# A change to a kernel

A Trainium2 kernel in raw Bass. Each change is traced through the code before it is run; then its result is given, and at the end why.

## The inputs

From the reference program:

~~~python
D_MODEL = 2048
BATCH = 1
SEQ = 256
DEPTH = 1
BRANCH_WIDTH = 1024
N_BRANCH = 3
GLA_HEADS = 4
GLA_DK = 128
GLA_DV = 256
GLA_RANK = 16
GLA_TAU = 16.0
GLA_CHUNK = 64
SWA_Q_HEADS = 16
SWA_KV_HEADS = 2
SWA_HEAD_DIM = 64
SWA_WINDOW = 128
MOBA_HEADS = 8
MOBA_HEAD_DIM = 128
MOBA_BLOCK = 256
MOBA_TOPK = 3
MOBA_Q_CHUNK = 16
DEEPNORM_ALPHA = (2 * DEPTH) ** 0.25
DEEPNORM_BETA = (8 * DEPTH) ** -0.25
LN_EPS = 1e-5
RMS_EPS = 1e-6
IN_SPLITS = (
    GLA_HEADS * GLA_DK, GLA_HEADS * GLA_DK, GLA_HEADS * GLA_DV, GLA_RANK, BRANCH_WIDTH,
    SWA_Q_HEADS * SWA_HEAD_DIM, SWA_KV_HEADS * SWA_HEAD_DIM, SWA_KV_HEADS * SWA_HEAD_DIM, BRANCH_WIDTH,
    MOBA_HEADS * MOBA_HEAD_DIM, MOBA_HEADS * MOBA_HEAD_DIM, MOBA_HEADS * MOBA_HEAD_DIM, BRANCH_WIDTH,
    N_BRANCH * D_MODEL,
)
VALUE_SEGMENTS = (2, 7, 11)
D_IN = sum(IN_SPLITS)
_first_inputs = first_inputs
_narrow_inputs = first_inputs
MIX_WIDTH = D_MODEL
CONV_CH = MIX_WIDTH // 2
CONV_GROUPS = 8
CHUNK = 64
def setup_inputs(seed=0):
    out = dict(first_inputs(seed))
    for name, value in second_inputs(seed + 1).items():
        if name != "x":
            out[name + "_2"] = value
    for name, value in third_inputs(seed + 2).items():
        if name != "x":
            out[name + "_3"] = value
    return out
def setup_inputs(seed=0):
    import zlib
    import numpy as np
    out = dict(_drawn_inputs(seed))
    spreads = {}
    factors = {'swa_sinks': 3.647, 'b_i_3': 6.288}
    for name, (base, spread) in spreads.items():
        noise = np.random.default_rng([zlib.crc32(name.encode()), seed]).standard_normal(out[name].shape)
        drawn = base * np.exp(spread * noise) if base else spread * noise
        out[name] = __import__('jax').numpy.asarray(drawn.astype(out[name].dtype))
    for name, factor in factors.items():
        out[name] = (out[name] * factor).astype(out[name].dtype)
    return out
~~~

## The kernel

This version passes the check below. Parts that the changes do not touch are left out, as marked.

~~~python
import math
from contextlib import ExitStack, contextmanager
import concourse.bass as bass
from concourse import mybir
import numpy as np
F32 = mybir.dt.float32
F32R = mybir.dt.float32r
I32 = mybir.dt.int32
ALU = mybir.AluOpType
ACT = mybir.ActivationFunctionType
AX = mybir.AxisListType.X
ds = bass.ds
P = 128
S = 256
D = 2048
KT = D // P
CH = 2
TW = 512
RING = 4
AHEAD = RING - 1
NEG = -1.0e30
TAKEN = -3.0e38
ALPHA = 2.0 ** 0.25
LN_EPS, RMS_EPS = 1e-5, 1e-6
G_H, G_RANK, G_TAU = 4, 16, 16.0
BW = 1024
C_AQ, C_AV, C_ALR, C_AG = 0, 1024, 2048, 2064
C_BQ = C_AG + BW
C_BK = C_BQ + 1024
C_BV = C_BK + 128
C_BG = C_BV + 128
C_CQ = C_BG + BW
C_CV = C_CQ + 2048
C_CG = C_CV + 1024
C_MG = C_CG + BW
CONV_W, SHORT_W, GD_H = 31, 4, 8
D_FF2 = 5632
C_QKV2, C_Z2, C_BA2 = 2048, 5120, 6144
A_H, M_H, D_H = 6, 6, 4
C_VA = 1536
C_QI = 2304
C_KI = C_QI + 512
C_WI = C_KI + 64
C_QM = C_WI + 8
C_VM = C_QM + 1536
C_OM = C_VM + 768
C_IF = C_OM + 768
C_QC = C_IF + 12
C_VC = C_QC + 1024
TOPK = 64
D_FF3 = 8192
SHRINK = 2.0 ** -40
LARGE = 1.0e20
ROOT_MAX = math.sqrt(2.0 ** 128 / P) * SHRINK
R_DWW, R_DWB, R_CLG, R_CLB = 0, 31, 32, 33
R_SCW = 34
R_BM = R_SCW + SHORT_W * 3
R_GLAB = R_BM + 6
R_MNG, R_CNG, R_GLAG = R_GLAB + 1, R_GLAB + 2, R_GLAB + 3
R_CM = R_GLAG + 1
T_GDNW = 2
R_ALL = 64
MERGE = KT // CH + BW // P // CH
WIDTHS = {"alr": G_RANK, "bkv": 3 * P, "ba": 16, "va": 384, "kwi": P + 8, "vm": 384, "om": 384, "if": 12}
PIECES = {"bkv": 3, "kwi": 2}
class Count:
    def __init__(self):
        self.n, self.i, self.per = {}, None, {}
    def now(self, sem, k=0):
        v = self.n.get(sem, 0)
        self.n[sem] = v + k
        return v if self.i is None else v + self.i * self.per[sem]
    def next(self, sem, k=1):
        self.now(sem, k)
        return self.now(sem)
    @contextmanager
    def loop(self, eng, times, per):
        start = {s: self.n.get(s, 0) for s in per}
        with eng.Fori(0, times) as i:
            self.i, self.per = i, per
            yield i
        self.i, self.per = None, {}
        for s, k in per.items():
            assert self.n.get(s, 0) == start[s] + k, (s, self.n.get(s, 0) - start[s], k)
            self.n[s] = start[s] + times * k
class Section:
    def __init__(self, n, chunks, first, tiles, last):
        self.n, self.chunks, self.first, self.tiles, self.last = n, chunks, first, tuple(tiles), last
    def more(self, it):
        return it * (2 * self.chunks // RING)
    def chunk(self, u, c):
        return self.first + u * self.chunks + c
def plan_weights():
# ... lines 94 to 100 left out
    tiles, plan, widths, landed = [0, 0], {}, [], []
    for name, n in order:
        chunks = {"down2": D_FF2 // P // CH, "down3": D_FF3 // P // CH}.get(name, KT // CH)
        plan[name] = Section(n, chunks, len(widths), tiles, name == order[-1][0])
# ... lines 105 to 113 left out
    return plan, widths, landed
def tiles_of(eng, n, unroll=False, opens=False):
    pairs = n // 2
    alone = pairs if unroll else min(1, pairs) if opens else 0
    if pairs - alone == 1:
        alone = pairs
    for i in range(alone):
        yield 2 * i, 0, i
        yield 2 * i + 1, 1, i
    if alone < pairs:
        with eng.Fori(alone, pairs) as i:
            for u in (0, 1):
                yield 2 * i + u, u, i
    if n % 2:
        yield n - 1, 0, pairs
def build(nc, I, out):
    plan, widths, landed = plan_weights()
    ctx = ExitStack()
    with ctx:
        free = [-(-nc.sbuf_base // 32) * 32]
        def sb(name, shape, dt=F32, at=None):
            if at is None:
                at = free[0]
                free[0] += -(-4 * int(np.prod(shape[1:])) // 32) * 32
            return nc.alloc_sbuf_tensor_at(name, shape, dt, offset=at)
        def sem(name):
            return ctx.enter_context(nc.semaphore(name))
        ring = sb("ring", [P, RING, CH, TW])
        w_hi = sb("w_hi", [P, RING, CH, TW], F32R)
        w_lo = sb("w_lo", [P, RING, CH, TW], F32R)
# ... lines 144 to 149 left out
        ARENA = 20480
        arena_at = free[0]
        arena = sb("arena", [P, ARENA])
        def rounded(name, at, *shape):
            return sb(name, [P, *shape], F32R, arena_at + 4 * at)
# ... lines 155 to 166 left out
        colp = sb("colp", [P, 8, R_ALL])
# ... lines 168 to 171 left out
        ps = ctx.enter_context(nc.psum_tensor("ps", [P, 8, 512], F32))
        def area(at, *shape):
            n = int(np.prod(shape))
            assert at + n <= ARENA, (at, shape)
            v = arena[:, at:at + n]
            if len(shape) == 2:
                v = v.rearrange("p (a b) -> p a b", b=shape[1])
            elif len(shape) == 3:
                v = v.rearrange("p (a b c) -> p a b c", b=shape[1], c=shape[2])
            return v
        def cols(at, n):
            return small[:, at:at + n]
# ... lines 184 to 192 left out
        w_landed = [sem(f"w_landed{s}") for s in range(RING)]
        hi_ready = [sem(f"hi_ready{s}") for s in range(RING)]
        lo_ready = [sem(f"lo_ready{s}") for s in range(RING)]
        w_used = [sem(f"w_used{s}") for s in range(RING)]
        xh_ready, y_hi_ready, y_split = sem("xh_ready"), sem("y_hi_ready"), sem("y_split")
        narrow_ready, narrowT_ready, y_part = sem("narrow_ready"), sem("narrowT_ready"), sem("y_part")
        h_primed_hi, h_primed = sem("h_primed_hi"), sem("h_primed")
        tile_done = [sem(f"tile_done{u}") for u in range(2)]
        tile_free = [sem(f"tile_free{u}") for u in range(2)]
        x_landed = [sem(f"x_landed{c}") for c in range(4)]
        par_landed, ln_landed = sem("par_landed"), sem("ln_landed")
        out_written = sem("out_written")
        iotas, consts, ident_ready = sem("iotas"), sem("consts"), sem("ident_ready")
        dve_order, act_order, pool_order = sem("dve_order"), sem("act_order"), sem("pool_order")
        table_ready, tableT_ready, table_zeroed = sem("table_ready"), sem("tableT_ready"), sem("table_zeroed")
        xTp_ready, xTp_used = sem("xTp_ready"), sem("xTp_used")
        x_cols = sem("x_cols")
        var_ready, std_ready, rstd_ready = sem("var_ready"), sem("std_ready"), sem("rstd_ready")
        stage_over = sem("stage_over")
        gate_ready = sem("gate_ready")
        logits_ready, logits_used = sem("logits_ready"), sem("logits_used")
        max_ready, exp_done, probs_ready = sem("max_ready"), sem("exp_done"), sem("probs_ready")
        probsT_ready, probsT_out, o_ready, o_used = sem("probsT_ready"), sem("probsT_out"), sem("o_ready"), sem("o_used")
        sq_ready, ss_ready, root_ready = sem("sq_ready"), sem("ss_ready"), sem("root_ready")
        mm_ready, mm_used, vec_ready, act_ready = sem("mm_ready"), sem("mm_used"), sem("vec_ready"), sem("act_ready")
        fac_ready, fac_used = sem("fac_ready"), sem("fac_used")
        lam_landed, hid_ready = sem("lam_landed"), sem("hid_ready")
        conv_ready, silu_done = sem("conv_ready"), sem("silu_done")
        lm_ready, xp_ready, xs_ready, yp_ready, inv_ready = (sem(k) for k in (
            "lm_ready", "xp_ready", "xs_ready", "yp_ready", "inv_ready"))
        y1 = area(0, 24, S)
        mergedT = area(6144, KT, S)
        sig = ln_gb[:, 0, 0:4 * S].rearrange("p (a s) -> p a s", a=4)
        mtmp = ln_gb[:, 0, 4 * S:8 * S].rearrange("p (a s) -> p a s", a=4)
        a_qk, a_v, a_gate = area(6144, 8, S), area(8192, 2, BW), area(10240, 8, S)
        a_b, a_e = area(12288, 4, S), area(13312, 2, 4, S)
        a_qe = area(15360, 2, 4, S)
        a_ke = area(17408, 2, 4, S)
        a_sq, a_rn = area(13312, 8, S), area(15360, 4, S)
        a_at = ln_gb[:, 0, 0:4 * 384].rearrange("p (h n) -> p h n", h=4)
        s_q, s_kd, s_v, s_gate = area(6144, 8, S), area(8192, 2, S), area(10240, 2, P), area(12288, 8, S)
        m_qk, m_v, m_gate = area(6144, 16, S), area(10240, 2, BW), area(12288, 8, S)
        AT1 = 14336
        y2 = area(0, KT, S)
        c_qkv, c_z = area(4096, 24, S), area(10240, 8, S)
        HP, RP = CONV_W - 1, SHORT_W - 1
        c_h = area(12288, 8, HP + S)
        c_acc = area(14576, 8, S)
        c_raw = area(16624, 2, 4, RP + S)
        c_sq = area(12288, 8, S)
        c_mu, c_rs = area(18696, S), area(18952, S)
        l2_sq, l2_rn = xT[:, 0:KT, :], area(12288, 16, S)
# ... lines 245 to 263 left out
        scw = small[:, 288:384].rearrange("p (k c) -> p k c", k=SHORT_W)
# ... lines 265 to 307 left out
            def __init__(self, kind, pairs, dv, at, q, k, v):
                self.kind, self.pairs, self.dv = kind, pairs, dv
                self.outs = 1 if kind == "diff" else 2
                self.halves = kind in ("swa", "diff")
                self.q, self.k, self.v = q, k, v
                self.sm = [area(at + 2304 * e, 2, 384) for e in range(2)]
                self.p = [area(at + 2304 * e + 768, 2, 384) for e in range(2)]
                self.pT = [area(at + 2304 * e + 1536, 2, 384) for e in range(2)]
            def logits(self, i, u):
                return (4, 0)[i % 2] + u
# ... lines 318 to 328 left out
        def _(sp):
            n = Count()
            def held(v):
                return v if isinstance(v, int) else sp.snap(v)
            def load(g, more, pieces):
                if g >= RING:
                    sp.wait_ge(lo_ready[g % RING], g // RING + more)
                at = 0
                for src in pieces:
                    sp.dma_start(ring[:, g % RING, :, at:at + src.shape[1]], src.rearrange(row, p=P))\
                      .then_inc(w_landed[g % RING], 16)
                    at += src.shape[1]
            def rows(c):
                return slice(c * CH * P, (c + 1) * CH * P)
            def tile_loads(name, w, col, width=TW, second=None, after=None):
                sec = plan[name]
                for t, u, it in tiles_of(sp, sec.n):
                    at = held(col + t * width if second is None else col + u * second + it * width)
                    for c in range(sec.chunks):
                        load(sec.chunk(u, c), sec.more(it), [w[rows(c), ds(at, width)]])
                        if after is not None and t == 0:
                            after(c)
            def parameters(c):
                if c == RING:
                    sp.wait_ge(table_zeroed, 1)
                if c < RING:
                    return
                for dst, src in params[5 * (c - RING):5 * (c - RING) + 5]:
                    sp.dma_start(dst, src).then_inc(par_landed, 16)
            def piece_loads(name, w, pieces):
                sec = plan[name]
                for c in range(sec.chunks):
                    load(sec.chunk(0, c), 0, [w[rows(c), col:col + width] for col, width in pieces])
# ... lines 362 to 387 left out
            tile_loads("qkv", w, C_QKV2)
# ... lines 389 to 398 left out
            tile_loads("qkm", w, C_QM)
            tile_loads("vm", w, C_VM, 384)
            tile_loads("om", w, C_OM, 384)
            piece_loads("if", w, [(C_IF, 12)])
            tile_loads("qkc", w, C_QC)
            tile_loads("vc", w, C_VC)
            tile_loads("wout3", I["w_out_3"], 0)
            tile_loads("up3", I["w_up_3"], 0)
            tile_loads("down3", I["w_down_3"], 0)
            for c in range(4):
                sp.wait_ge(x_cols, 4 * 4 + c + 1)
                sp.dma_start(out.rearrange("(t p) c -> p t c", p=P)[:, :, c * TW:(c + 1) * TW],
                             xtok[:, :, c * TW:(c + 1) * TW]).then_inc(out_written, 16)
            sp.wait_ge(out_written, 4 * 16)
        posi = area(2048, P)
        posj = area(2048 + P, P)
        posx = area(2048 + 2 * P, P)
        posy = area(2048 + 3 * P, P)
        @block.gpsimd
        def _(pool):
            n = Count()
            pool.iota(posi.bitcast(I32), [[1, P]], base=0, channel_multiplier=0).then_inc(iotas, 1)
            pool.iota(posj.bitcast(I32), [[0, P]], base=0, channel_multiplier=1).then_inc(iotas, 1)
            pool.memset(table[:], 0.0).then_inc(table_zeroed, 1)
            for name in ("qkv", "z", "ba"):
                sec = plan[name]
                for t, u, it in tiles_of(pool, sec.n):
                    for c in range(AHEAD, AHEAD + sec.chunks):
                        g, more = sec.chunk(u, c), sec.more(it)
                        s = g % RING
                        pool.wait_ge(hi_ready[s], g // RING + 1 + more)
                        pool.tensor_tensor(w_lo[:, s, :, 0:widths[g]], ring[:, s, :, 0:widths[g]],
                                           w_hi[:, s, :, 0:widths[g]].bitcast(F32), ALU.subtract).then_inc(lo_ready[s], 1)
        @block.tensor
        def _(pe):
            n = Count()
            def products(out, left, right, start, stop):
                first = pe.matmul(out, left[0], right[0], start=start, stop=False)
                pe.matmul(out, left[0], right[1], start=False, stop=False)
                return first, pe.matmul(out, left[1], right[0], start=False, stop=stop)
            def chunk(g, more):
                pe.wait_ge(lo_ready[g % RING], g // RING + 1 + more)
            def tile(kind, u, g, more, chunks, src, width, opens=None):
                for c in range(chunks):
                    s = (g + c) % RING
                    if opens is not None:
                        normed, base = opens
                        if c in (2, 4):
                            transpose_x(range(c + 2, c + 4), normed)
                        pe.wait_ge(xTp_used, base + c + 1)
                    chunk(g + c, more)
                    x = src(c, s)
                    for k in range(CH):
                        for e in range(width // P if kind == "F" else 2):
                            go, end = c == 0 and k == 0, c == chunks - 1 and k == CH - 1
                            if kind == "F":
                                out, go = ps[:, 2 * u + e // 2, (e % 2) * S:(e % 2) * S + S], go and e % 2 == 0
                                end = end and (e % 2 == 1 or e == width // P - 1)
                                wv = [v[:, s, k, e * P:(e + 1) * P] for v in (w_hi, w_lo)]
                                first, last = products(out, wv, [v[:, k, :] for v in x], go, end)
                            else:
# ... lines 460 to 465 left out
            def stationary(hi, lo, at=0):
                return lambda c, s: [v[:, at + c * CH:at + (c + 1) * CH, :] for v in (hi, lo)]
            def project(name, kind, src=stationary(x_hi, x_lo), width=TW):
                sec = plan[name]
                for t, u, it in tiles_of(pe, sec.n):
                    pe.wait_ge(tile_free[u], sec.tiles[u] + it)
                    tile(kind, u, sec.chunk(u, 0), sec.more(it), sec.chunks, src, width).then_inc(tile_done[u], 1)
            def project_opening(name, normed=True):
                sec, base = plan[name], n.now(xTp_used)
                transpose_x(range(4), normed)
                for t, u, it in tiles_of(pe, sec.n, opens=True):
                    pe.wait_ge(tile_free[u], sec.tiles[u] + it)
                    tile("F", u, sec.chunk(u, 0), sec.more(it), sec.chunks, stationary(x_hi, x_lo), TW,
                         (normed, base) if isinstance(t, int) and t == 0 else None).then_inc(tile_done[u], 1)
            def in_parts(parts):
                def src(c, s):
                    pe.wait_ge(y_part, parts(c))
                    return stationary(y_hi, y_lo)(c, s)
                return src
# ... lines 485 to 508 left out
            def by_token(m, bank, nar):
                pe.wait_ge(narrow_ready, n.next(narrow_ready))
                for t in range(2):
                    last = pe.transpose(ps[:, bank, S + t * m:S + (t + 1) * m], nar[0:m, t * P:(t + 1) * P], ident[0:m, 0:m])
                last.then_inc(narrowT_ready, 1)
            def transpose_x(groups, normed):
                for g in groups:
                    if g % 2 == 0 and normed:
                        pe.wait_ge(x_cols, n.next(x_cols))
                    elif g % 2 == 0:
                        pe.wait_ge(x_landed[g // 2], 16)
                    pe.wait_ge(xTp_used, max(0, n.now(xTp_used, 1) - 3))
                    for k in range(2):
                        for t in range(2):
                            last = pe.transpose(ps[:, 4 + g % 4, k * S + t * P:k * S + (t + 1) * P],
                                                xtok[:, t, (2 * g + k) * P:(2 * g + k + 1) * P], ident[:])
                    last.then_inc(xTp_ready, 1)
            def attend(A):
                pe.wait_ge(gate_ready, n.next(gate_ready))
                def logits(i):
                    if i >= A.pairs:
                        return
                    if i >= 2:
                        pe.wait_ge(logits_used, n.next(logits_used, 2))
                    for u in range(2):
                        q, k, b = A.q(i, u), A.k(i, u), A.logits(i, u)
                        pe.matmul(ps[:, b, 0:P], q[:, 0:P], k[:, 0:P], start=True, stop=True)
                        pe.matmul(ps[:, b, P:384], q[:, P:S], k[:, 0:S], start=True, stop=True).then_inc(logits_ready, 1)
# ... lines 537 to 556 left out
            def square_sums(src, heads, tiles):
                pe.wait_ge(sq_ready, n.next(sq_ready))
                for g in range(heads // 2):
                    if g >= 4:
                        pe.wait_ge(root_ready, n.next(root_ready))
                    for e in range(tiles):
                        v = src[:, 2 * g * tiles:(2 * g + 2) * tiles, :].rearrange("p (h e) s -> p h e s", e=tiles)
                        last = pe.matmul(ps[:, 4 + g % 4, :].rearrange("p (h s) -> p h s", h=2), ones[:], v[:, :, e, :],
                                         start=(e == 0), stop=(e == tiles - 1))
                    last.then_inc(ss_ready, 1)
                pe.wait_ge(root_ready, n.next(root_ready, min(4, heads // 2)))
# ... lines 568 to 570 left out
            pe.wait_ge(par_landed, 16 * len(params))
            pe.wait_ge(xTp_used, n.now(xTp_used))
            for t in range(8):
                last = pe.transpose(ps[:, 4, t * R_ALL:(t + 1) * R_ALL], table[0:R_ALL, t * P:(t + 1) * P],
# ... lines 575 to 584 left out
            for lv in range(8):
                pe.wait_ge(fac_ready, n.next(fac_ready))
                b = 4 + 2 * (lv % 2)
                if lv < 7:
                    pe.wait_ge(mm_used, max(0, n.now(mm_used, 1) - 1))
                    for h in range(G_H):
                        for c in range(2):
# ... lines 592 to 594 left out
                else:
                    pe.wait_ge(mm_used, max(0, n.now(mm_used, 1) - 1))
                    for h in range(G_H):
                        last = pe.matmul(ps[:, b, h * P:(h + 1) * P], a_ke[:, 1, h, 0:P], a_qe[:, 1, h, P:S],
                                         start=True, stop=True)
                last.then_inc(mm_ready, 1)
            pe.wait_ge(fac_ready, n.next(fac_ready))
            pe.wait_ge(mm_used, max(0, n.now(mm_used, 1) - 1))
            for h in range(G_H):
                for c in range(2):
# ... lines 605 to 607 left out
            last.then_inc(mm_ready, 1)
            pe.wait_ge(mm_used, n.now(mm_used))
            for h in range(G_H):
                for e in range(2):
# ... lines 612 to 627 left out
            with pe.Fori(0, 4) as j:
                for b in range(3):
                    it, g, more = 3 * j + b, sec.first + b * MERGE, j * (3 * MERGE // RING)
                    pe.wait_ge(tile_free[0], sec.tiles[0] + it)
                    tile("F", 0, g, more, sec.chunks, stationary(x_hi, x_lo), TW).then_inc(tile_done[0], 1)
                    pe.wait_ge(tile_free[1], sec.tiles[1] + it)
                    if b == 0:
# ... lines 635 to 643 left out
            def channel_sums(b, src):
                pe.wait_ge(conv_ready, n.next(conv_ready))
                for t in range(8):
                    last = pe.matmul(ps[:, b, 0:S], ones[:], src[:, t, :], start=(t == 0), stop=(t == 7))
                last.then_inc(mm_ready, 1)
# ... lines 649 to 699 left out
            def by_head(b, left, right):
                for h in range(GD_H):
                    last = pe.matmul(ps[:, b + h // 4, (h % 4) * P:(h % 4 + 1) * P], left(h), right(h),
                                     start=True, stop=True)
                last.then_inc(mm_ready, 1)
# ... lines 705 to 718 left out
            project_opening("gu")
            pe.wait_ge(h_primed, AHEAD)
            project("down2", "T", hidden)
            project_opening("qka")
# ... lines 723 to 762 left out
            project_opening("up3")
            pe.wait_ge(h_primed, 2 * AHEAD)
            project("down3", "T", hidden)
        @block.scalar
        def _(act):
            n = Count()
            def link(ins):
                ins.then_inc(act_order, 1)
                act.wait_ge(act_order, n.next(act_order))
            for c in range(4):
                act.dma_start(xtok[:, :, c * TW:(c + 1) * TW], I["x"].rearrange("(t p) c -> p t c", p=P)[:, :, c * TW:(c + 1) * TW])\
                   .then_inc(x_landed[c], 16)
            def split(g, more=0, rows=None):
                s, width = g % RING, TW
                if isinstance(more, int):
                    g, more = g + more * RING, 0
                    if g >= len(widths):
                        return
                    width = widths[g]
                act.wait_ge(w_landed[s], landed[g] + more * 16)
                if g >= RING:
                    act.wait_ge(w_used[s], g // RING + more)
                last = act.activation(w_hi[:, s, :, 0:width], ring[:, s, :, 0:width], ACT.Copy)
                if rows is not None:
                    last = act.activation(h_hi[:, s], hid[:, rows:rows + CH, :], ACT.Copy)
                last.then_inc(hi_ready[s], 1)
            def splits(sec, u, it, hidden=False, before=None):
                for c in range(AHEAD, AHEAD + sec.chunks):
                    if before is not None:
                        before(c - AHEAD)
                    split(sec.chunk(u, c), sec.more(it), c % sec.chunks * CH if hidden else None)
            def pass_by(*names, hidden=False, unroll=False):
                for name in names:
                    for t, u, it in tiles_of(act, plan[name].n, unroll):
                        splits(plan[name], u, it, hidden)
            def root_table():
                act.activation(stat[:, 62:63], one, ACT.Sqrt)
            def opening(t, then=None):
                def before(c):
                    if c < 3:
                        take_x(range(4, 4) if c == 0 and t is None else range(4) if c == 0 else range(2 * c + 2, 2 * c + 4))
                    elif c == 3 and then is not None:
                        then()
                return before if t is None or isinstance(t, int) and t == 0 else None
            def prime_hidden(name):
                for c in range(AHEAD):
                    s = plan[name].chunk(0, c) % RING
                    act.activation(h_hi[:, s], hid[:, c * CH:(c + 1) * CH, :], ACT.Copy).then_inc(h_primed_hi, 1)
            def take_x(groups):
                for g in groups:
                    act.wait_ge(xTp_ready, n.next(xTp_ready))
                    act.activation(x_hi[:, 2 * g:2 * g + 2, :].rearrange("p a s -> p (a s)"), ps[:, 4 + g % 4, :], ACT.Copy)\
                       .then_inc(xh_ready, 1)
            def load_ln(g, b):
                act.dma_start(ln_gb[:, 0, :], g.to_broadcast([P, D])).then_inc(ln_landed, 16)
                act.dma_start(ln_gb[:, 1, :], b.to_broadcast([P, D])).then_inc(ln_landed, 16)
            def gates(name, dst, func, width=TW):
                sec = plan[name]
                per = width // P
                for t, u, it in tiles_of(act, sec.n):
                    splits(sec, u, it)
                    act.wait_ge(tile_done[u], sec.tiles[u] + it + 1)
                    act.activation(dst[:, ds(t * per, per), :].rearrange("p a s -> p (a s)"),
                                   ps[:, 2 * u:2 * u + 2, :].rearrange("p a s -> p (a s)")[:, 0:per * S],
                                   func).then_inc(tile_free[u], 1)
# ... lines 828 to 849 left out
            def roots(dst, heads, scale, eps):
                for g in range(heads // 2):
                    act.wait_ge(ss_ready, n.next(ss_ready))
                    last = act.activation(dst[:, 2 * g:2 * g + 2, :].rearrange("p a s -> p (a s)"), ps[:, 4 + g % 4, :],
                                          ACT.Sqrt, bias=eps, scale=scale)
                    last.then_inc(root_ready, 1)
            def ln_roots():
                act.wait_ge(var_ready, n.next(var_ready))
                act.activation(stat[:, 28:30], stat[:, 26:28], ACT.Sqrt, bias=eps_ln).then_inc(std_ready, 1)
# ... lines 859 to 887 left out
            with act.Fori(0, 4) as j:
                for b in range(3):
                    g, more = sec.first + b * MERGE + AHEAD, j * (3 * MERGE // RING)
                    for c in range(sec.chunks):
                        if c + AHEAD == sec.chunks - 1:
                            new = g - AHEAD + sec.chunks
                            act.wait_ge(lo_ready[new % RING], new // RING + more)
                            act.dma_start(ring[:, new % RING],
                                          I["w_branch"][b * BW:b * BW + CH * P, ds(j * TW, TW)].rearrange(row, p=P))                               .then_inc(w_landed[new % RING], 16)
# ... lines 897 to 911 left out
            def hidden_gate(name, then):
                sec = plan[name]
                for t, u, it in tiles_of(act, sec.n, opens=True):
                    splits(sec, u, it, before=opening(t, then))
                    if u == 0:
                        act.wait_ge(tile_done[0], sec.tiles[0] + it + 1)
                        act.wait_ge(tile_free[1], sec.tiles[1] + it)
                        act.activation(f_sg[:, 0].rearrange("p a s -> p (a s)"),
                                       ps[:, 0:2, :].rearrange("p a s -> p (a s)"), ACT.Silu).then_inc(tile_free[0], 1)
# ... lines 921 to 932 left out
            for u in range(2):
                splits(sec, u, 0)
                act.wait_ge(vec_ready, n.next(vec_ready, 3))
                v = c_qkv[:, 12 * u:12 * u + 12]
                act.activation(v, v, ACT.Silu).then_inc(silu_done, 1)
                act.wait_ge(tile_done[u], sec.tiles[u] + 1)
                act.activation(c_z[:, 4 * u:4 * u + 4, :].rearrange("p a s -> p (a s)"),
                               ps[:, 2 * u:2 * u + 2, :].rearrange("p a s -> p (a s)"), ACT.Silu).then_inc(tile_free[u], 1)
            pass_by("ba")
            act.wait_ge(vec_ready, n.next(vec_ready))
            act.activation(c_sq, c_acc, ACT.Square).then_inc(conv_ready, 1)
            act.wait_ge(vec_ready, n.next(vec_ready))
            act.activation(t_beta, t_ba[:, :, 0:8], ACT.Sigmoid)
# ... lines 946 to 979 left out
            def third_rows():
                load_ln(I["ln1_g_3"], I["ln1_b_3"])
                for r, name in enumerate(("lam_q1_3", "lam_k1_3", "lam_q2_3", "lam_k2_3")):
                    act.dma_start(lam_rows[:, r], I[name].to_broadcast([P, 64])).then_inc(lam_landed, 16)
# ... lines 984 to 988 left out
            for t, u, it in tiles_of(act, 3):
                splits(plan["qkm"], u, it)
                act.wait_ge(vec_ready, n.next(vec_ready))
                v = e_qk[:, 4 * t:4 * t + 4]
                act.activation(v, v, ACT.Silu).then_inc(silu_done, 1)
            pass_by("vm")
            gates("om", e_gate, ACT.Sigmoid, 384)
# ... lines 996 to 1030 left out
        def _(dve):
            n = Count()
            def link(ins):
                ins.then_inc(dve_order, 1)
                dve.wait_ge(dve_order, n.next(dve_order))
            def tt(o, a, b, op):
                return dve.tensor_tensor(o, a, b, op)
            def tsc(o, a, s1, op0, s2=None, op1=ALU.bypass):
                return dve.tensor_scalar(o, a, s1, s2, op0, op1)
            def stt(o, a, s, b, op0, op1, **kw):
                return dve.scalar_tensor_tensor(o, a, s, b, op0, op1, **kw)
# ... lines 1042 to 1079 left out
            def take_table():
                dve.wait_ge(tableT_ready, 1)
                link(dve.tensor_copy(colp[:].rearrange("p t r -> p (t r)"), ps[:, 4, :]))
                for b in range(3):
                    last = dve.tensor_copy(bmc[:, b, :].rearrange("p (a t) -> p a t", a=2),
                                           colp[:, :, R_BM + 2 * b:R_BM + 2 * b + 2].rearrange("p t a -> p a t"))
                last.then_inc(table_ready, 1)
            def split(g, more=0, rows=None):
                s, width = g % RING, TW
                if isinstance(more, int):
                    g, more = g + more * RING, 0
                    if g >= len(widths):
                        return
                    width = widths[g]
                dve.wait_ge(hi_ready[s], g // RING + 1 + more)
                last = tt(w_lo[:, s, :, 0:width], ring[:, s, :, 0:width], w_hi[:, s, :, 0:width].bitcast(F32), ALU.subtract)
                if rows is not None:
                    last = tt(h_lo[:, s], hid[:, rows:rows + CH, :], h_hi[:, s].bitcast(F32), ALU.subtract)
                last.then_inc(lo_ready[s], 1)
            def splits(sec, u, it, hidden=False, before=None):
                for c in range(AHEAD, AHEAD + sec.chunks):
                    if before is not None:
                        before(c - AHEAD)
                    split(sec.chunk(u, c), sec.more(it), c % sec.chunks * CH if hidden else None)
            def pass_by(*names):
                for name in names:
                    for t, u, it in tiles_of(dve, plan[name].n):
                        splits(plan[name], u, it)
            def opening(t):
                def before(c):
                    if c == 0:
                        take_x(range(2))
                        normed_cols(2)
                        take_x(range(2, 4))
                    elif c < 3:
                        if c == 1:
                            normed_cols(3)
                        take_x(range(2 * c + 2, 2 * c + 4))
                return before if isinstance(t, int) and t == 0 else None
            def prime_hidden(name, times):
                for c in range(AHEAD):
                    s = plan[name].chunk(0, c) % RING
                    dve.wait_ge(h_primed_hi, AHEAD * times + c + 1)
                    tt(h_lo[:, s], hid[:, c * CH:(c + 1) * CH, :], h_hi[:, s].bitcast(F32), ALU.subtract)\
                        .then_inc(h_primed, 1)
            def take_x(groups):
                for g in groups:
                    dve.wait_ge(xh_ready, n.next(xh_ready))
                    lo, hi = (v[:, 2 * g:2 * g + 2, :].rearrange("p a s -> p (a s)") for v in (x_lo, x_hi))
                    tt(lo, ps[:, 4 + g % 4, :], hi.bitcast(F32), ALU.subtract).then_inc(xTp_used, 1)
            def split_y(y, a, b):
                link(dve.tensor_copy(y_hi[:, a:b], y[:, a:b]))
                tt(y_lo[:, a:b], y[:, a:b], y_hi[:, a:b].bitcast(F32), ALU.subtract).then_inc(y_part, 1)
                dve.wait_ge(y_part, n.next(y_part))
            def take(name, dst, kind, width=TW, before=None):
# ... lines 1135 to 1146 left out
            def take_narrow(name, m, bank, nar, dst):
                dve.wait_ge(tile_done[0], plan[name].tiles[0] + 1)
                dve.tensor_copy(nar[0:m], ps[0:m, bank, 0:S]).then_inc(narrow_ready, 1)
                dve.wait_ge(narrowT_ready, n.next(narrowT_ready))
                dve.tensor_copy(dst, ps[:, bank, S:S + 2 * m]).then_inc(tile_free[0], 1)
                dve.wait_ge(tile_free[0], plan[name].tiles[0] + 1)
            def wait_gates(name):
                sec = plan[name]
                for u in range(2):
                    dve.wait_ge(tile_free[u], sec.tiles[u] + (sec.n + 1 - u) // 2)
            def over():
                dve.sem_inc(stage_over, 1)
# ... lines 1159 to 1216 left out
                def results(i):
                    dve.wait_ge(o_ready, n.next(o_ready))
                    if kind == "swa":
                        last = tt(y[:, i], ps[:, 2, 0:S], gate[:, i], ALU.mult)
                    elif kind == "diff":
                        last = dve.tensor_copy(y[:, i], ps[:, 2, 0:S])
                    elif gate is None:
                        last = dve.tensor_copy(y[:, 2 * i:2 * i + 2, :], ps[:, 2:4, 0:S])
                    else:
                        last = tt(y[:, 2 * i:2 * i + 2, :], ps[:, 2:4, 0:S], gate[:, 2 * i:2 * i + 2, :], ALU.mult)
                    last.then_inc(o_used, 1)
# ... lines 1228 to 1236 left out
            def inverse_roots(dst, heads):
                dve.wait_ge(root_ready, n.next(root_ready, heads // 2))
                link(dve.reciprocal(dst, dst))
            def centred(c):
                for t in range(2):
                    xv = xtok[:, t, c * TW:(c + 1) * TW]
                    last = stt(xv, xv, stat[:, 2 + 2 * t:3 + 2 * t], ln_gb[:, 0, c * TW:(c + 1) * TW], ALU.subtract, ALU.mult)
                last.then_inc(dve_order, 1)
            def scaled(c):
                dve.wait_ge(dve_order, n.next(dve_order))
                for t in range(2):
                    xv = xtok[:, t, c * TW:(c + 1) * TW]
                    last = stt(xv, xv, stat[:, 28 + t:29 + t], ln_gb[:, 1, c * TW:(c + 1) * TW], ALU.mult, ALU.add)
                last.then_inc(x_cols, 1)
            def normed_cols(c):
                centred(c)
                scaled(c)
# ... lines 1254 to 1275 left out
            def at_start(t):
                def before(c):
                    if t == 0 and c in (1, 2):
                        take_x(range(2 * c + 2, 2 * c + 4))
                    elif t == 1 or c > 2:
                        next(made, None)
                return before
# ... lines 1283 to 1298 left out
            for h in range(G_H):
                tsc(a_b[:, h], ps[:, 4 + h // 2, (h % 2) * S:(h % 2 + 1) * S], colp[:, h, R_GLAB:R_GLAB + 1], ALU.add)\
                    .then_inc(dve_order, 1)
            dve.wait_ge(dve_order, n.next(dve_order, G_H))
            stt(a_e[:, 0], a_b, -1.0, a_b, ALU.mult, ALU.min).then_inc(vec_ready, 1)
            link(tsc(a_b, a_b, 0.0, ALU.min))
# ... lines 1305 to 1311 left out
            QS = float(P) ** -0.5
            q4, k4 = a_qk[:, 0:4], a_qk[:, 4:8]
            def level_factors(lv):
                half = 1 << lv
                bv = a_b.rearrange("p h (c w) -> p (h c) w", w=2 * half)
                mid = bv[:, :, half - 1:half].to_broadcast([P, 4 * S // (2 * half), 2 * half])
                e = a_e[:, lv % 2]
                link(tt(e.rearrange("p h (c w) -> p (h c) w", w=2 * half), bv, mid, ALU.subtract))
                stt(e, e, -1.0, e, ALU.mult, ALU.min).then_inc(vec_ready, 1)
# ... lines 1321 to 1354 left out
            for e in range(2):
                ya = y1[:, 0:8].rearrange("p (h e) s -> p h e s", e=2)[:, :, e, :]
                ga = a_gate.rearrange("p (h e) s -> p h e s", e=2)[:, :, e, :]
                stt(ya, ya, colp[:, e, R_GLAG:R_GLAG + 1], ga, ALU.mult, ALU.mult).then_inc(dve_order, 1)
            dve.wait_ge(dve_order, n.next(dve_order, 2))
            inverse_roots(a_rn, G_H)
            for e in range(2):
# ... lines 1362 to 1388 left out
            with n.loop(dve, 4, {dve_order: 4}) as j:
                for b in range(3):
                    for c in range(MERGE):
                        split(sec.first + b * MERGE + c + AHEAD, j * (3 * MERGE // RING))
                    dve.wait_ge(tile_done[1], sec.tiles[1] + 3 * j + b + 1)
                    dve.wait_ge(tile_free[0], sec.tiles[0] + 3 * j + b + 1)
                    up = ps[:, 2:4, :].rearrange("p a s -> p (a s)")
                    sg = sig.rearrange("p a s -> p (a s)")
                    mt = mtmp.rearrange("p a s -> p (a s)")
                    md = mergedT[:, ds(4 * j, 4), :].rearrange("p a s -> p (a s)")
                    tt(md if b == 0 else mt, sg, up, ALU.mult).then_inc(tile_free[1], 1)
                    dve.wait_ge(tile_free[1], sec.tiles[1] + 3 * j + b + 1)
                    if b:
                        link(tt(md, md, mt, ALU.add))
                hi, lo = (v[:, ds(4 * j, 4), :].rearrange("p a s -> p (a s)") for v in (m_hi, m_lo))
                link(dve.tensor_copy(hi, md))
                link(tt(lo, md, hi.bitcast(F32), ALU.subtract))
            over()
            layer_norm("wo")
            def hidden_up(name):
                sec = plan[name]
                for t, u, it in tiles_of(dve, sec.n, opens=True):
                    splits(sec, u, it, before=opening(t))
                    if u == 1:
                        dve.wait_ge(tile_done[1], sec.tiles[1] + it + 1)
                        dve.wait_ge(tile_free[0], sec.tiles[0] + it + 1)
                        tt(hid[:, ds(4 * it, 4), :].rearrange("p a s -> p (a s)"), f_sg[:, 0].rearrange("p a s -> p (a s)"),
                           ps[:, 2:4, :].rearrange("p a s -> p (a s)"), ALU.mult).then_inc(tile_free[1], 1)
            for k in range(SHORT_W):
                link(dve.tensor_copy(scw[:, k, :].rearrange("p (a t) -> p a t", a=3),
                                     colp[:, :, R_SCW + 3 * k:R_SCW + 3 * k + 3].rearrange("p t a -> p a t")))
            dve.memset(c_h[:, :, 0:HP], 0.0)
            dve.memset(c_raw[:, :, :, 0:RP], 0.0)
            sec = plan["cval"]
            for t, u, it in tiles_of(dve, sec.n, True):
                splits(sec, u, it, before=opening(t))
                dve.wait_ge(tile_done[u], sec.tiles[u] + it + 1)
                dve.tensor_copy(c_h[:, 4 * t:4 * t + 4, HP:HP + S],
                                ps[:, 2 * u:2 * u + 2, :].rearrange("p a (c s) -> p (a c) s", c=2))\
                   .then_inc(tile_free[u], 1)
            pass_by("cgate")
            wait_gates("cgate")
            link(tt(c_h[:, :, HP:HP + S], c_h[:, :, HP:HP + S], c_acc, ALU.mult))
            def wide_conv(t):
                before = n.now(dve_order, 2 * CONV_W)
                for k in range(CONV_W):
                    for e in range(2):
                        acc = c_acc[:, ds(t + e, 1), :].rearrange("p a s -> p (a s)")
                        win = c_h[:, ds(t + e, 1), k:k + S].rearrange("p a s -> p (a s)")
                        tap, bias = (colp[:, ds(t + e, 1), r:r + 1].rearrange("p a s -> p (a s)")
                                     for r in (R_DWW + k, R_DWB))
                        if k == 0:
                            last = tsc(acc, win, tap, ALU.mult, bias, ALU.add)
                        else:
                            dve.wait_ge(dve_order, before + 2 * (k - 1) + e + 1)
                            last = stt(acc, win, tap, acc, ALU.mult, ALU.add)
                        last.then_inc(dve_order, 1)
                dve.wait_ge(dve_order, before + 2 * CONV_W)
            sec = plan["qkv"]
            with n.loop(dve, sec.n // 2, {dve_order: 2 * (CONV_W + 3)}) as i:
                for u in range(2):
                    t = 2 * i + u
                    dve.wait_ge(tile_free[u], sec.tiles[u] + i + 1)
                    for k in range(SHORT_W):
                        for c in range(4):
                            o = c_qkv[:, ds(4 * t + c, 1), :].rearrange("p a s -> p (a s)")
                            r = c_raw[:, u, c, k:k + S]
                            wk = scw[:, k, ds(4 * t + c, 1)]
                            last = tsc(o, r, wk, ALU.mult) if k == 0 else stt(o, r, wk, o, ALU.mult, ALU.add)
                        if k < SHORT_W - 1:
                            link(last)
                        else:
                            last.then_inc(vec_ready, 1)
                wide_conv(2 * i)
            wide_conv(6)
            dve.sem_inc(conv_ready, 1)
            dve.wait_ge(mm_ready, n.next(mm_ready))
            link(tsc(c_mu, ps[:, 4, 0:S], 1.0 / 1024, ALU.mult))
            tt(c_acc, c_acc, c_mu.unsqueeze(1).to_broadcast([P, 8, S]), ALU.subtract).then_inc(vec_ready, 1)
            take_narrow("ba", 16, 0, nar_ba, t_ba.rearrange("p t c -> p (t c)"))
            link(tt(t_x, t_ba[:, :, 8:16], gdndt.unsqueeze(1).to_broadcast([P, 2, 8]), ALU.add))
            stt(t_e, t_x, -1.0, t_x, ALU.mult, ALU.min).then_inc(vec_ready, 1)
            dve.wait_ge(act_ready, n.next(act_ready))
            link(stt(t_x, t_x, 0.0, t_e, ALU.max, ALU.add))
            link(stt(t_g, t_x, -1.0, t_A.unsqueeze(1).to_broadcast([P, 2, 8]), ALU.mult, ALU.mult))
            dve.wait_ge(act_ready, n.next(act_ready))
            link(dve.reciprocal(c_rs, c_rs))
            dve.wait_ge(mm_ready, n.next(mm_ready))
            tt(c_acc, c_acc, c_rs.unsqueeze(1).to_broadcast([P, 8, S]), ALU.mult).then_inc(vec_ready, 1)
            dve.wait_ge(act_ready, n.next(act_ready))
            for g in range(8):
                dve.wait_ge(root_ready, n.next(root_ready))
                rn, v = l2_rn[:, 2 * g:2 * g + 2], c_qkv[:, 2 * g:2 * g + 2]
                link(dve.reciprocal(rn, rn))
                last = stt(v, v, float(P) ** -0.5 if g < 4 else 1.0, rn, ALU.mult, ALU.mult)
            link(last)
            dve.sem_inc(fac_ready, 1)
            dve.wait_ge(mm_ready, n.next(mm_ready))
            dve.tensor_copy(t_gc.rearrange("p t c -> p (t c)"), ps[:, 0, 0:16])
# ... lines 1488 to 1526 left out
            dve.wait_ge(mm_ready, n.next(mm_ready))
            tt(d_vb[:, 1], d_vb[:, 1], flat(2), ALU.subtract).then_inc(fac_ready, 1)
            dve.wait_ge(mm_ready, n.next(mm_ready))
            dve.tensor_copy(d_vn[:, 1], flat(0)).then_inc(fac_ready, 1)
# ... lines 1531 to 1612 left out
            dve.wait_ge(mm_used, n.next(mm_used))
            dve.wait_ge(silu_done, 5)
            dve.sem_inc(gate_ready, 1)
            attention(mls, float(P) ** -0.5, None, y3[:, 6:12])
# ... lines 1617 to 1657 left out
_INS = [
# ... lines 1659 to 1664 left out
def _flat(name, a):
    if name == "w_branch":
        return a.reshape(-1, a.shape[-1])
    if name == "x":
        return a.reshape(a.shape[1:])
    return a.reshape(-1, a.shape[-1])
def kernel(**inputs):
# ... lines 1672 to 1675 left out
    for name in _INS:
        a = np.ascontiguousarray(_flat(name, np.asarray(inputs[name])))
        arrays[f"in_{name}"] = a
        aps[name] = nc.dram_tensor(f"in_{name}", a.shape, mybir.dt.from_np(a.dtype), kind="ExternalInput").ap()
    out = nc.dram_tensor("out", (S, D), F32, kind="ExternalOutput").ap()
# ... lines 1681 to 1684 left out
~~~

## The check

Each version is built for the chip and then run in the instruction-level simulator with its race detector on. The run must end, and the outputs must be finite and agree with the reference within bounds. A version can fail by a data race, a semaphore race, a deadlock, NaN or inf, wrong values, a read of memory that it has not written, or a refusal by the build. The simulator fills memory that was never written with NaN and refuses most reads of bytes that still belong to an earlier tile.

## Change 1, to the kernel above

~~~diff
--- before.py
+++ after.py
@@ -420,15 +420,6 @@
             pool.iota(posi.bitcast(I32), [[1, P]], base=0, channel_multiplier=0).then_inc(iotas, 1)
             pool.iota(posj.bitcast(I32), [[0, P]], base=0, channel_multiplier=1).then_inc(iotas, 1)
             pool.memset(table[:], 0.0).then_inc(table_zeroed, 1)
-            for name in ("qkv", "z", "ba"):
-                sec = plan[name]
-                for t, u, it in tiles_of(pool, sec.n):
-                    for c in range(AHEAD, AHEAD + sec.chunks):
-                        g, more = sec.chunk(u, c), sec.more(it)
-                        s = g % RING
-                        pool.wait_ge(hi_ready[s], g // RING + 1 + more)
-                        pool.tensor_tensor(w_lo[:, s, :, 0:widths[g]], ring[:, s, :, 0:widths[g]],
-                                           w_hi[:, s, :, 0:widths[g]].bitcast(F32), ALU.subtract).then_inc(lo_ready[s], 1)
         @block.tensor
         def _(pe):
             n = Count()
@@ -1414,11 +1405,6 @@
                         dve.wait_ge(tile_free[0], sec.tiles[0] + it + 1)
                         tt(hid[:, ds(4 * it, 4), :].rearrange("p a s -> p (a s)"), f_sg[:, 0].rearrange("p a s -> p (a s)"),
                            ps[:, 2:4, :].rearrange("p a s -> p (a s)"), ALU.mult).then_inc(tile_free[1], 1)
-            for k in range(SHORT_W):
-                link(dve.tensor_copy(scw[:, k, :].rearrange("p (a t) -> p a t", a=3),
-                                     colp[:, :, R_SCW + 3 * k:R_SCW + 3 * k + 3].rearrange("p t a -> p a t")))
-            dve.memset(c_h[:, :, 0:HP], 0.0)
-            dve.memset(c_raw[:, :, :, 0:RP], 0.0)
             sec = plan["cval"]
             for t, u, it in tiles_of(dve, sec.n, True):
                 splits(sec, u, it, before=opening(t))
@@ -1426,6 +1412,11 @@
                 dve.tensor_copy(c_h[:, 4 * t:4 * t + 4, HP:HP + S],
                                 ps[:, 2 * u:2 * u + 2, :].rearrange("p a (c s) -> p (a c) s", c=2))\
                    .then_inc(tile_free[u], 1)
+            for k in range(SHORT_W):
+                link(dve.tensor_copy(scw[:, k, :].rearrange("p (a t) -> p a t", a=3),
+                                     colp[:, :, R_SCW + 3 * k:R_SCW + 3 * k + 3].rearrange("p t a -> p a t")))
+            dve.memset(c_h[:, :, 0:HP], 0.0)
+            dve.memset(c_raw[:, :, :, 0:RP], 0.0)
             pass_by("cgate")
             wait_gates("cgate")
             link(tt(c_h[:, :, HP:HP + S], c_h[:, :, HP:HP + S], c_acc, ALU.mult))
@@ -1443,11 +1434,20 @@
                             dve.wait_ge(dve_order, before + 2 * (k - 1) + e + 1)
                             last = stt(acc, win, tap, acc, ALU.mult, ALU.add)
                         last.then_inc(dve_order, 1)
+                    if k % 2:
+                        yield
                 dve.wait_ge(dve_order, before + 2 * CONV_W)
+                yield
             sec = plan["qkv"]
             with n.loop(dve, sec.n // 2, {dve_order: 2 * (CONV_W + 3)}) as i:
+                wide = wide_conv(2 * i)
                 for u in range(2):
                     t = 2 * i + u
+                    for c in range(AHEAD, AHEAD + sec.chunks):
+                        split(sec.chunk(u, c), sec.more(i))
+                        next(wide)
+                    if u:
+                        next(wide, None)
                     dve.wait_ge(tile_free[u], sec.tiles[u] + i + 1)
                     for k in range(SHORT_W):
                         for c in range(4):
@@ -1459,8 +1459,13 @@
                             link(last)
                         else:
                             last.then_inc(vec_ready, 1)
-                wide_conv(2 * i)
-            wide_conv(6)
+            wide = wide_conv(6)
+            for t, u, it in tiles_of(dve, plan["z"].n):
+                for c in range(AHEAD, AHEAD + plan["z"].chunks):
+                    split(plan["z"].chunk(u, c))
+                    next(wide)
+            next(wide, None)
+            pass_by("ba")
             dve.sem_inc(conv_ready, 1)
             dve.wait_ge(mm_ready, n.next(mm_ready))
             link(tsc(c_mu, ps[:, 4, 0:S], 1.0 / 1024, ALU.mult))
~~~

### Trace

1. The diff, hunk by hunk:
 - Pool loses its loop over `qkv`, `z`, `ba`, which waited on `hi_ready[s]`, wrote `w_lo[:, s]` and incremented `lo_ready[s]`.
 - DVE loses the `scw` copies (four links on `dve_order`) and the two memsets (`c_h` columns 0:30, `c_raw` columns 0:3) in front of `cval`.
 - The same lines return after `cval`, in front of `pass_by("cgate")`.
 - `wide_conv` becomes a generator, with a `yield` after each odd `k` and one after the final wait.
 - The qkv loop creates `wide = wide_conv(2 * i)`, and each tile half runs 8 pairs of `split` and `next(wide)`. When `u` is 1, one more `next(wide, None)` follows.
 - After the loop, `wide_conv(6)` is interleaved with the `z` splits, and then `pass_by("ba")` runs.

2. Removed Pool block: are all its increments replaced? The waits that go with it are `hi_ready[s] >= g // RING + 1 + more`. DVE `split` holds the same wait, the same subtract and the same `lo_ready[s]` increment. `qkv` spans columns 2048 to 5120, so 6 tiles of 512 and `sec.n // 2` = 3 trips. `chunks` is `KT // CH` = 8. Per trip, u=0 splits chunks 3..10 and u=1 splits 11..18 relative to `first`, with `more` = 4i. Trip 0 covers 3..18, trip 1 covers 19..34 and trip 2 covers 35..50. That is 48 chunks, exactly Pool's set.

3. For `z`, columns 5120 to 6144 give 2 tiles. `tiles_of` has pairs = 1 and `pairs - alone == 1`, so both are unrolled with `it` = 0. `split(plan["z"].chunk(u, c))` uses more = 0, which equals `sec.more(0)`. `ba` goes through `pass_by`, which takes care of its width through `widths[g]`. The replacement is complete.

4. Are the operands legal on DVE? `w_lo`, `ring` and `w_hi` are SBUF tensors at full partitions, as in DVE's other splits. All inputs start at partition 0, so the hang condition that the Trainium skill gives on its VectorE page for inputs in different quadrants does not apply.

5. Moved memsets: could the later place destroy or miss data? The `cval` copies write `c_h[..., HP:HP + S]`, columns 30 to 285, and the memset writes 0 to 29, so they are disjoint. The first windowed reader is `wide_conv`, after the memset and after a linked DVE `tt` on `c_h`. The `c_raw` memset covers columns 0:3; the short convolution reads `c_raw[:, u, c, k:k + S]` later on DVE. The act-side writer of `c_raw` is not printed, so its columns cannot be confirmed, but the zeros still precede the DVE reads.

6. Does moving the `scw` copies unsettle `dve_order`? Each `link` both counts and increments one at its own place. The `cval` opening's `centred`/`scaled` use `n.next(dve_order)` in trace order as well. Counts and hardware values stay equal there. `scw` is read first in the qkv loop, after four links. This closes.

7. Generator length: `k % 2` is true for 1, 3, ..., 29, which gives 15 yields, plus one after the final wait, so 16 in all. A trip makes 8 + 8 = 16 `next(wide)` calls, none of which raises `StopIteration`. The 16th runs k=30 and the final wait. The `next(wide, None)` then ends the generator. The 16 calls in `z` match too.

8. Loop assertion: `wide_conv` counts 2 * 31 = 62, and the short convolution links 3 times per u, so 6. The sum 68 equals `2 * (CONV_W + 3)`. The build's own assertion passes.

9. Is the moment of counting still right? `before = n.now(dve_order, 2 * CONV_W)` runs at the first `next(wide)` and adds all 62 to the Python count at once. Let B be the value of `dve_order` at entry to trip 0. Then `before` = B and the count becomes B + 62.

10. Hardware increments up to the first short convolution: the first `next` emits k=0 and k=1, which is 4 increments. Each later call emits two more k's. After 8 calls k=0..15 have been emitted, so 32 increments and `dve_order` = B + 32. The waits within, `before + 2 * (k - 1) + e + 1`, reach at most B + 30 at k=15, e=1, and earlier increments satisfy them.

11. Next, for u=0, comes `dve.wait_ge(tile_free[u], ...)`, and then k=0 of the short convolution with four `tsc` and `link(last)`. `link` emits `ins.then_inc(dve_order, 1)`, bringing the hardware to B + 33. It then waits for `n.next(dve_order)`: the count B + 62 becomes B + 63. The wait is `dve_order >= B + 63`.

12. Can anything supply the missing 30? `dve_order` is incremented on DVE in every printed line (`link`, `centred`, `wide_conv` and direct `then_inc`). The other engines have `act_order` and `pool_order`. The remaining 30 convolution increments, k=16..30, are emitted after this wait on the same DVE stream, in the u=1 half. DVE cannot reach them while it waits. The value stays at B + 33 for ever.

13. Does the loop's register term rescue it? Inside `n.loop`, `now` returns `v + i * 68`. At i=0 that term is zero, so the target is B + 63 in trip 0. Before the change the call to `wide_conv` came after both halves, and all 62 increments were emitted before any later link, so early counting did no harm.

14. Could the stop come sooner or as another fault? The u=0 splits need `hi_ready` from ACT, which does not depend on the hung link; PE and SP can feed 8 chunks. Interleaved convolutions touch `c_acc` rows 0 and 1 and read `c_h`, both on DVE and linked before. No unordered access shows up on the printed lines before the wait. For u=1, the waits on `before` + 2(k-1)+e+1 would also be met three increments early, a weak ordering, but DVE never gets there. In the `z` part no `link` stands between the nexts, so that placement alone would be sound.

15. Weighing: the self-wait in trip 0, B + 33 against B + 63, is certain on every schedule. The three-increment slack in u=1 lies behind it and cannot be met first. The forecast is that DVE stops at the first short-convolution link in the qkv loop, PE and the others starve behind it, and the run ends as a deadlock.

Verdict before the run: it deadlocks (chance of passing: 3 in 100).

### Result

The version deadlocked.

~~~text
DeadlockException: Deadlock detected!
simulate(): machine quiescent with 41 timeline(s) still parked — deadlock:
  core 0 I-17352: parked on SemWait { wait: SyncWait { sync_type: semaphore, id: 114, ant_name: Some("w_used2"), wait_mode: sem_ge_reg, wait_value: None, wait_reg: Some("Activation_tmp_17343") }, receive_overhead_ns: 8 }
  core 0 I-24860: parked on SemWait { wait: SyncWait { sync_type: semaphore, id: 96, ant_name: Some("barrier_Pool_Activation_PE_DVE_SP_gather"), wait_mode: sem_ge_imm, wait_value: Some(4), wait_reg: None }, receive_overhead_ns: 8 }
  core 0 I-24946: parked on SemWait { wait: SyncWait { sync_type: semaphore, id: 111, ant_name: Some("lo_ready3"), wait_mode: sem_ge_reg, wait_value: None, wait_reg: Some("SP_tmp_989") }, receive_overhead_ns: 0 }
  core 0 I-25224: parked on SemWait { wait: SyncWait { sync_type: semaphore, id: 138, ant_name: Some("dve_order"), wait_mode: sem_ge_reg, wait_value: None, wait_reg: Some("DVE_tmp_21565") }, receive_overhead_ns: 11 }
  core 0 I-8425: parked on SemWait { wait: SyncWait { sync_type: semaphore, id: 111, ant_name: Some("lo_ready3"), wait_mode: sem_ge_reg, wait_value: None, wait_reg: Some("PE_tmp_8347") }, receive_overhead_ns: 29 }
[cut]
~~~

## Trying a fix

Steps 9 to 12 found it. The message's `dve_order` wait, I-25224 through `DVE_tmp_21565`, is their self-wait, B + 33 against B + 63; the `lo_ready3` and `w_used2` waits starve behind it. Each `k` must count its own two increments, which also cures step 14's slack.

~~~diff
--- before.py
+++ after.py
@@ -1422,6 +1422,7 @@
             link(tt(c_h[:, :, HP:HP + S], c_h[:, :, HP:HP + S], c_acc, ALU.mult))
             def wide_conv(t):
-                before = n.now(dve_order, 2 * CONV_W)
+                at = None
                 for k in range(CONV_W):
+                    before, at = at, n.now(dve_order, 2)
                     for e in range(2):
                         acc = c_acc[:, ds(t + e, 1), :].rearrange("p a s -> p (a s)")
@@ -1432,10 +1433,10 @@
                             last = tsc(acc, win, tap, ALU.mult, bias, ALU.add)
                         else:
-                            dve.wait_ge(dve_order, before + 2 * (k - 1) + e + 1)
+                            dve.wait_ge(dve_order, before + e + 1)
                             last = stt(acc, win, tap, acc, ALU.mult, ALU.add)
                         last.then_inc(dve_order, 1)
                     if k % 2:
                         yield
-                dve.wait_ge(dve_order, before + 2 * CONV_W)
+                dve.wait_ge(dve_order, at + 2)
                 yield
             sec = plan["qkv"]
~~~

The first link now counts B + 32 and waits for B + 33, which it reaches. At `k` = 16 `before` still names the increments of `k` = 15, whatever links stand between. The trip still counts 62 + 6 = 68. The remaining risk is a second fault in left-out lines: `pass_by("ba")` now precedes `conv_ready`, and would stall if PE waits for it before `ba`. Likely PE projects `ba` first, so a pass is expected. Chance of passing: 86 in 100.

The patched version passed the check.

The run confirms that the simulator's check passes with counting per `k`; the patched version was not run on a chip. It also bears out the forecast's guess at left-out PE lines, that `pass_by("ba")` before `conv_ready` does not stall. The patch cures the fault and keeps every interleaving. "Each `k` must count its own two increments" is too strict: a counter used by the convolution alone would serve too.

## Why change 1 failed

A wait cannot be met by increments that follow it on its own stream: this rule, read from the code, decides the case. In the original kernel the whole `wide_conv(2 * i)` ran between links, and that protected the early counting. A chip would hang too (not run); the Trainium skill's page on debugging hangs lists unsatisfiable semaphore waits as a cause.

The trace in hindsight. The forecast was right, and steps 9 to 12 decided it. The result settles step 14's question whether another stop comes first: DVE is parked on `dve_order`, not on `hi_ready` or `tile_free`. Step 14 also named a second fault, convolution waits in the `u` = 1 half met three increments early through the links. It puts this too widely: the two waits of `k` = 16 ask for B + 31 and B + 32, which are exactly the increments of `k` = 15, issued before the links. The slack begins at `k` = 17 and reaches the final wait. The patched version does not have it, since `before` is now the count booked just before the previous `k` issued its own increments, with every link issued up to that point. Step 5 left the writer of `c_raw` open, as it is not printed; the patched version's pass shows no fault there.

To carry over. When a block that books its semaphore increments in advance becomes a generator interleaved with other users of that semaphore, compare the booked count with the increments actually issued at each wait on that semaphore, both between two resumptions and inside the generator after one.
